# A change to a kernel

A Trainium2 kernel in Tile for eight cores. Each change is traced through the code before it is run; then its result is given, and at the end why.

## The inputs

From the reference program:

~~~python
D_MODEL = 1024
BATCH = 1
SEQ = 512
DEPTH = 2
HEAD_DIM = 64
NSA_Q_HEADS = 6
NSA_KV_HEADS = 2
NSA_HPG = NSA_Q_HEADS // NSA_KV_HEADS
NSA_WIDTH = NSA_Q_HEADS * HEAD_DIM
N_BRANCH = 3
NSA_KV_COLS = N_BRANCH * 2 * NSA_KV_HEADS * HEAD_DIM
CMP_BLOCK = 32
CMP_STRIDE = 16
CMP_HIDDEN = 64
SEL_BLOCK = 64
SEL_TOP_N = 16
WINDOW = 512
FORCE_SCORE = 1.0e4
GLA_HEADS = 6
GLA_DK = 32
GLA_DV = 64
GLA_WIDTH = GLA_HEADS * GLA_DV
GLA_GATE_RANK = 16
GLA_GATE_NORM = 16.0
GLA_CHUNK = 64
POOL_WINDOWS = (2, 4, 8, 16)
POOL_GROUPS = 4
POOL_GROUP = 64
POOL_WIDTH = POOL_GROUPS * POOL_GROUP
MIX_WIDTH = NSA_WIDTH + GLA_WIDTH + POOL_WIDTH
SPLIT_SIZES = (NSA_WIDTH, NSA_KV_COLS, NSA_Q_HEADS * N_BRANCH,
               GLA_HEADS * GLA_DK, GLA_HEADS * GLA_DK, GLA_WIDTH, GLA_GATE_RANK, GLA_WIDTH,
               POOL_WIDTH)
P_IN = sum(SPLIT_SIZES)
D_FF = 4 * D_MODEL
ROPE_THETA = 500000.0
ROPE_DIM = HEAD_DIM // 4
Q_BLOCK = 128
SEL_Q_BLOCK = 32
LN_EPS = 1e-5
def setup_float32(seed: int = 0) -> dict:
    key = jax.random.key(0)
    ks = jax.random.split(key, 20)
    L, D = DEPTH, D_MODEL
    nrm = lambda k, shape, s: jax.random.normal(k, shape, jnp.float32) * s
    return {
        "x": nrm(ks[0], (BATCH, SEQ, D), 1.0),
        "w_in": nrm(ks[1], (L, D, P_IN), D ** -0.5),
        "cmp_pos": nrm(ks[2], (L, 2, CMP_BLOCK, HEAD_DIM), 0.1),
        "cmp_w1": nrm(ks[3], (L, 2, CMP_BLOCK * HEAD_DIM, CMP_HIDDEN), (CMP_BLOCK * HEAD_DIM) ** -0.5),
        "cmp_w2": nrm(ks[4], (L, 2, CMP_HIDDEN, HEAD_DIM), CMP_HIDDEN ** -0.5),
        "gla_w_gate2": nrm(ks[5], (L, GLA_GATE_RANK, GLA_HEADS * GLA_DK), GLA_GATE_RANK ** -0.5),
        "gla_b_gate": nrm(ks[6], (L, GLA_HEADS * GLA_DK), 0.01),
        "gla_norm_g": 1.0 + nrm(ks[7], (L, GLA_WIDTH), 0.02),
        "pool_w": nrm(ks[8], (L, POOL_GROUPS, POOL_GROUP, POOL_GROUP), POOL_GROUP ** -0.5),
        "pool_scale": 1.0 + nrm(ks[9], (L, POOL_WIDTH), 0.02),
        "w_out": nrm(ks[10], (L, MIX_WIDTH, D), MIX_WIDTH ** -0.5 * DEEPNORM_BETA),
        "ln1_g": 1.0 + nrm(ks[11], (L, D), 0.02),
        "ln1_b": nrm(ks[12], (L, D), 0.02),
        "w_up": nrm(ks[13], (L, D, D_FF), D ** -0.5),
        "w_down": nrm(ks[14], (L, D_FF, D), D_FF ** -0.5 * DEEPNORM_BETA),
        "ln2_g": 1.0 + nrm(ks[15], (L, D), 0.02),
        "ln2_b": nrm(ks[16], (L, D), 0.02),
    }
def setup_float32(seed=0):
    import zlib
    import numpy as np
    out = dict(_drawn_inputs(seed))
    spreads = {}
    factors = {'cmp_pos': 6.798,
     'gla_w_gate2': 2.845,
     'gla_b_gate': 8.0,
     'gla_norm_g': 8.0,
     'pool_scale': 8.0}
    for name, (base, spread) in spreads.items():
        noise = np.random.default_rng([zlib.crc32(name.encode()), seed]).standard_normal(out[name].shape)
        drawn = base * np.exp(spread * noise) if base else spread * noise
        out[name] = __import__('jax').numpy.asarray(drawn.astype(out[name].dtype))
    for name, factor in factors.items():
        out[name] = (out[name] * factor).astype(out[name].dtype)
    return out
def setup_inputs():
    return {k: jnp.asarray(v).astype(jnp.bfloat16) for k, v in setup_float32(0).items()}
~~~

## The kernel

This version passes the check below. Parts that the changes do not touch are left out, as marked.

~~~python
import ml_dtypes
import numpy as np
import concourse.bass as bass
import concourse.tile as tile
from concourse import mybir
AF = mybir.ActivationFunctionType
ALU = mybir.AluOpType
AX = mybir.AxisListType
BF = mybir.dt.bfloat16
F32 = mybir.dt.float32
G8 = [list(range(8))]
NEG = -1.0e30
ALPHA = (2 * 2) ** 0.25
C8 = ("core_a", "core_b", "hbm")
O_Q, O_KV, O_GATE, O_GQ, O_GK, O_GV, O_GLR, O_GOG, O_PU, P_IN = (
    0, 384, 1152, 1170, 1362, 1554, 1938, 1954, 2338, 2594)
def input_shard_spec():
    return {
        "x": (None, C8, None),
        "w_up": (None, None, C8),
        "w_down": (None, C8, None),
    }
def _tables():
    offs, foffs = {}, {}
    cols, fcols = [], []
    for r in range(8):
        parts = {}
        i64 = np.arange(64)
        pos = 64 * r + i64
        parts["ident"] = np.eye(128)
        perm = np.zeros((128, 128))
        for g in range(2):
            for d in range(8):
                perm[g * 64 + d, g * 64 + d + 8] = 1
                perm[g * 64 + d + 8, g * 64 + d] = 1
        parts["perm"] = perm
        inv = 500000.0 ** (-np.arange(8) * 2.0 / 16)
        ang = pos[None, :] * inv[:, None]
        cos = np.ones((64, 64))
        sin = np.zeros((64, 64))
        cos[0:8] = np.cos(ang)
        cos[8:16] = np.cos(ang)
        sin[0:8] = -np.sin(ang)
        sin[8:16] = np.sin(ang)
        cos, sin = np.tile(cos, (2, 1)), np.tile(sin, (2, 1))
        parts["cosk"], parts["sink"] = cos, sin
        parts["cosq"], parts["sinq"] = cos * 0.125, sin * 0.125
        nsel = np.zeros((128, 128))
        nsel[0, 0:64] = nsel[1, 64:128] = 1
        parts["nsel"] = nsel
        parts["i2"] = np.tile(np.eye(64), (2, 1))
        n = np.arange(32)
        cm = np.where((16 * n[None, :] + 31 <= pos[:, None]) & (n[None, :] < 31), 0.0, NEG)
        parts["cmask"] = np.tile(cm, (2, 1))
        tri = np.where(i64[:, None] <= i64[None, :], 1.0, 0.0)
        parts["triu"] = np.tile(tri / 16, (2, 1))
        parts["tril"] = np.tile((1 - tri) / 16, (2, 1))
        parts["caus"] = np.tile(tri, (2, 1))
        parts["one16"] = np.full((128, 1), 1.0 / 16)
        blk = np.zeros((128, 3))
        for hh in range(3):
            blk[32 * hh:32 * hh + 32, hh] = 1
        parts["blk"] = blk
        ao = np.zeros((128, 4, 64))
        ah = np.zeros((128, 4, 64))
        for g, w in enumerate((2, 4, 8, 16)):
            for i in range(64):
                t = 64 * r + i
                cnt = min(t + 1, w)
                for s in range(max(0, t - w + 1), t + 1):
                    if s >= 64 * r:
                        ao[(g // 2) * 64 + s - 64 * r, g, i] += 1.0 / cnt
                    else:
                        ah[(r - 1) * 16 + (s - 64 * (r - 1) - 48), g, i] += 1.0 / cnt
                ao[(g // 2) * 64 + i, g, i] -= 1.0
        parts["aown"], parts["ahalo"] = ao.reshape(128, 256), ah.reshape(128, 256)
        sel = np.zeros((128, 4, 64))
        for q in range(4):
            for rr in range(8):
                for a in range(16):
                    sel[rr * 16 + a, q, 32 * (q // 2) + 2 * a + q % 2] = 1
        parts["sel"] = sel.reshape(128, 256)
        parts["ai"] = np.eye(128) * ALPHA
        key = np.arange(512)
        mask = np.where(key[None, :] <= pos[:, None], 0.0, NEG)
        parts["mask"] = np.tile(mask, (2, 1))
        o = 0
        for k, v in parts.items():
            offs[k] = (o, o + v.shape[1])
            o += v.shape[1]
        cols.append(np.concatenate(list(parts.values()), axis=1))
        fp = {}
        fp["npm"] = -0.5 * np.kron(np.ones((2, 2)), np.eye(64))
        fp["pm"] = 0.5 * np.kron(np.ones((2, 2)), np.eye(64))
        tp = np.zeros((128, 8))
        tp[8, r:] = -1.0e4
        for c2 in range(8):
            for c1 in range(8):
                if c1 < c2 < r:
                    tp[c2, c1] = 1.0
        fp["tp"] = tp
        fp["valid"] = np.tile((pos >= 31).astype(np.float64)[:, None], (2, 1))
        o = 0
        for k, v in fp.items():
            foffs[k] = (o, o + v.shape[1])
            o += v.shape[1]
        fcols.append(np.concatenate(list(fp.values()), axis=1))
    return (np.stack(cols).astype(ml_dtypes.bfloat16), offs,
            np.stack(fcols).astype(np.float32), foffs)
def kernel(tc, ins, outs):
    nc = tc.nc
    PE, V, A, P, SY = nc.tensor, nc.vector, nc.scalar, nc.gpsimd, nc.sync
    out = outs[0]
    ctab, CO, ftab, FO = _tables()
    ncol, nfcol = ctab.shape[2], ftab.shape[2]
    ct_d = nc.inline_tensor(ctab, name="ctab")
    ft_d = nc.inline_tensor(ftab, name="ftab")
    A.preload_act_table_set("natural_log_exp_and_others")
    pid = SY.partition_id()
    SYNC = mybir.DependencyInfo(mybir.DependencyClass.Sync, mybir.DependencyReason.DATA)
    from contextlib import ExitStack
    ET = mybir.EngineType
    with ExitStack() as es:
        es.enter_context(tc.manual_schedule(engines={ET.PE, ET.Activation, ET.DVE, ET.SP}))
        cp = es.enter_context(tc.tile_pool(name="const", bufs=1))
        wp = es.enter_context(tc.tile_pool(name="wts", bufs=1))
        sp = es.enter_context(tc.tile_pool(name="work", bufs=1))
        psS = es.enter_context(tc.tile_pool(name="psS", bufs=1, space=bass.MemoryType.PSUM))
        psA = es.enter_context(tc.tile_pool(name="psA", bufs=3, space=bass.MemoryType.PSUM))
        psO = es.enter_context(tc.tile_pool(name="psO", bufs=2, space=bass.MemoryType.PSUM))
        def pa(shape, dt=F32, name="a"):
            return psA.tile(shape, dt, name=name, tag="a")
        def po_(shape, dt=F32, name="o"):
            return psO.tile(shape, dt, name=name, tag="o")
        def ps_(i, shape, dt=F32, name="s"):
            return psS.tile(shape, dt, name=f"{name}{i}", tag=f"s{i}")
        def mm(o, l, r, start, stop):
            return PE.matmul(o, l, r, start=start, stop=stop, skip_group_check=True)
        issued = []
        depth = [4]
        def load(o, i, after=None, small=False):
            d = SY.dma_start(out=o, in_=i)
            if after is not None:
                tc.add_manual_dep(d.ins, after.ins.name, SYNC, reason="pace")
            if small:
                return d
            if len(issued) >= depth[0]:
                tc.add_manual_dep(d.ins, issued[-depth[0]].ins.name, SYNC, reason="pace")
            issued.append(d)
            return d
        xo = cp.tile([64, 1024], BF, name="xo")
        load(xo[:], ins["x"][0])
        cst = cp.tile([128, ncol], BF, name="cst")
        nearly = CO["nsel"][0]
        def C(k):
            a, b = CO[k]
            return cst[:, a:b]
        fst = cp.tile([128, nfcol], F32, name="fst")
        def FC(k):
            a, b = FO[k]
            return fst[:, a:b]
        W = [{}, {}]
        def small_loads(l):
            w = W[l]
            w["posn"] = cp.tile([64, 64], BF, name=f"posn{l}")
            w["w2k"] = cp.tile([128, 64], BF, name=f"w2k{l}")
            w["w2a"] = cp.tile([17, 192], BF, name=f"w2a{l}")
            w["ngt"] = cp.tile([128, 192], BF, name=f"ngt{l}")
            w["wpbd"] = cp.tile([128, 2, 128], BF, name=f"wpbd{l}")
            V.memset(w["wpbd"][:], 0.0)
            w["psc"] = cp.tile([2, 128], BF, name=f"psc{l}")
            w["vec"] = cp.tile([128, 2], F32, name=f"vec{l}")
            w["cx"] = cp.tile([64, 2, 10, 16], BF, name=f"cx{l}")
            for k in ("ln1", "ln2"):
                rows = l == 1 and k == "ln2"
                w[k] = [cp.tile([128, 512], BF, name=f"{k}g{l}"), cp.tile([128 if rows else 2, 512], BF, name=f"{k}b{l}")]
            res = [(w["posn"][:], ins["cmp_pos"][l].rearrange("k j d -> (k j) d")),
                   (w["w2a"][0:16], ins["gla_w_gate2"][l]),
                   (w["w2a"][16:17], ins["gla_b_gate"][l:l + 1, :]),
                   (w["w2k"][:], ins["cmp_w2"][l].rearrange("k h d -> (k h) d"))]
            res.append((w["psc"][:], ins["pool_scale"][l].rearrange("(c p) -> c p", p=128)))
            for g in range(2):
                res.append((w["ngt"][64 * g:64 * g + 64, :],
                            ins["gla_norm_g"][l, 192 * g:192 * g + 192].partition_broadcast(64)))
            for b in range(2):
                res.append((w["wpbd"][64 * b:64 * b + 64, :, 64 * b:64 * b + 64],
                            ins["pool_w"][l].rearrange("(h b) c d -> b c h d", b=2)[b]))
            for k in ("ln1", "ln2"):
                for t, x in zip(w[k], "gb"):
                    v = ins[f"{k}_{x}"][l].rearrange("(n c) -> n c", n=2)
                    if t.shape[0] == 2:
                        res.append((t[:], v))
                    else:
                        for nh in range(2):
                            res.append((t[64 * nh:64 * nh + 64, :], v[nh].partition_broadcast(64)))
            return res
        def mixer_loads(l):
            w = W[l]
            r = ins["w_in"][l].rearrange("(k p) n -> p k n", p=128)
            w["kv"] = wp.tile([128, 8, 512], BF, name="kvw")
            w["kv0"] = wp.tile([128, 8, 256], BF, name="kvw0")
            w["rA"] = wp.tile([128, 8, 802], BF, name="rwA")
            w["q"] = wp.tile([128, 8, 384], BF, name="qw")
            w["rC"] = wp.tile([128, 8, 640], BF, name="rwC")
            w["w1"] = wp.tile([64, 2, 32, 64], BF, name="w1")
# ... lines 206 to 210 left out
            for i in range(2):
                for h in range(0, 32, 16):
                    c.append((w["w1"][:, i, h:h + 16], ins["cmp_w1"][l, i].rearrange("(j d) h -> d j h", d=64)[:, h:h + 16]))
            c += [(w["rC"][:, k:k + 2, :], r[:, k:k + 2, O_GOG:P_IN]) for k in range(0, 8, 2)]
            return a, b, c
        def load_wo(l, after=None, small=()):
            wo = W[l]["wo"] = wp.tile([128, 8, 1024], BF, name="wo")
            w_out = ins["w_out"][l]
            big = []
            for c in (6, 7):
                big.append((wo[:, c, :], w_out[128 * c:128 * c + 128, :]))
            for base, row in ((0, 0), (3, 384)):
                big.append((wo[:, base, :], w_out[row:row + 128, :]))
                big.append((wo[:, base + 1, :], w_out[row + 192:row + 320, :]))
                big.append((wo[0:64, base + 2, :], w_out[row + 128:row + 192, :]))
                big.append((wo[64:128, base + 2, :], w_out[row + 320:row + 384, :]))
            interleave(big, small, after)
        def load_ffn(l, after=None):
            wu = W[l]["wu"] = wp.tile([128, 8, 512], BF, name="wu")
            for k in range(0, 8, 4):
                load(wu[:, k:k + 4, :], ins["w_up"][l].rearrange("(k p) n -> p k n", p=128)[:, k:k + 4, :], after)
        def load_wd(l, after=None):
            wd = W[l]["wd"] = wp.tile([128, 4, 1024], BF, name="wd")
            for k in range(0, 4, 2):
                load(wd[:, k:k + 2, :], ins["w_down"][l].rearrange("(k p) n -> p k n", p=128)[:, k:k + 2, :], after)
        def interleave(big, small, after=None):
            small = list(small)
            for d, s_ in big:
                load(d, s_, after)
                if small:
                    load(*small.pop(0), after, True)
            for d, s_ in small:
                load(d, s_, after, True)
# ... lines 244 to 247 left out
        interleave(ml[0][0][:2], [])
        load(cst[:, 0:nearly], ct_d[bass.ds(pid, 1), :, 0:nearly].rearrange("o p c -> (o p) c"))
        interleave(ml[0][0][2:], [])
        load(cst[:, nearly:ncol], ct_d[bass.ds(pid, 1), :, nearly:ncol].rearrange("o p c -> (o p) c"))
        load(fst[:], ft_d[bass.ds(pid, 1), :, :].rearrange("o p c -> (o p) c"))
        ident = C("ident")
        ones = cp.tile([128, 256], BF, name="ones")
        V.memset(ones[:], 1.0)
        eps6 = cp.tile([128, 1], F32, name="eps6")
        V.memset(eps6[:], 1e-6)
        eps5 = cp.tile([128, 1], F32, name="eps5")
        V.memset(eps5[:], 1e-5)
        vp = cp.tile([128, 2, 65], BF, name="vp")
        V.memset(vp[:], 1.0)
        glrA = cp.tile([17, 64], BF, name="glrA")
        V.memset(glrA[:], 1.0)
        vpad = cp.tile([128, 2, 3, 64], BF, name="vpad")
        V.memset(vpad[:], 0.0)
        vc = cp.tile([32, 2, 65], BF, name="vc")
        V.memset(vc[:], 1.0)
        KA = [cp.tile([128, 2, 512], BF, name=f"KA{g}") for g in range(2)]
        mo = CO["mask"][0]
        kcA = [cp.tile([128, 32], BF, name=f"kcA{g}") for g in range(2)]
        qab = cp.tile([128, 2, 3, 64], BF, name="qab")
        V.memset(kcA[0][0:64, :], 0.0)
        V.memset(kcA[1][64:128, :], 0.0)
        qbd = cp.tile([96, 2, 3, 64], BF, name="qbd")
        V.memset(qbd[:], 0.0)
        blg = cp.tile([9, 192], F32, name="blg")
        V.memset(blg[:], 1.0)
        hT = sp.tile([128, 8, 64], BF, name="hT")
        for hf in range(2):
            ptx = pa([128, 4, 64], BF, "ptx")
            for c in range(4):
                cc_ = hf * 4 + c
# ... lines 283 to 287 left out
        def turn_small(l):
            w = W[l]
            cx = w["cx"]
            ppos = po_([64, 64], BF, "ppos")
            PE.transpose(ppos[:], w["posn"][:], ident[0:64, 0:64])
            A.copy(cx[:, :, 8:10, :], ppos[:].rearrange("p (k u j) -> p k u j", k=2, u=2))
            vec = w["vec"]
            pvt = po_([128, 2], BF, "pvt")
            PE.transpose(pvt[:], w["psc"][:], ident[0:2, 0:2])
            A.copy(vec[:], pvt[:])
        def busy(n):
            t = ps_(2, [128, 256], F32, "busy")
            for _ in range(n):
                mm(t[:], ones[:, 0:128], ones[:], True, True)
        def layer_norm(pz, gb, write):
            st = sp.tile([128, 2, 6], F32, name="lnst")
            for i in range(2):
                V.bn_stats(st[:, i, :], pz[i][:])
            mv = sp.tile([128, 2], F32, name="lnmv")
            V.bn_aggr(mv[:], st[:].rearrange("p a b -> p (a b)"))
            busy(6)
            pm = po_([128, 2], F32, "pm")
            mm(pm[:, 0:1], FC("npm"), mv[:, 0:1], True, True)
            V.scalar_tensor_tensor(mv[:, 1:2], mv[:, 0:1], mv[:, 0:1], mv[:, 1:2], op0=ALU.mult, op1=ALU.add)
            mm(pm[:, 1:2], FC("pm"), mv[:, 1:2], False, True)
            va = sp.tile([128, 2], F32, name="lnva")
            wz = [sp.tile([128, 256], BF, name=f"wz{i}") for i in range(2)]
            zn = [sp.tile([128, 256], BF, name=f"zn{i}") for i in range(2)]
            def shift(i):
                V.scalar_tensor_tensor(wz[i][:], pz[i][:], pm[:, 0:1], gb[0][:, 256 * i:256 * i + 256], op0=ALU.add, op1=ALU.mult)
            V.tensor_scalar(va[:, 0:1], pm[:, 0:1], pm[:, 0:1], pm[:, 1:2], op0=ALU.mult, op1=ALU.subtract)
            A.activation(va[:, 0:1], va[:, 0:1], AF.Ln, scale=-1.0, bias=eps5[:])
            A.activation(va[:, 1:2], va[:, 0:1], AF.Exp, scale=-0.5)
            shift(0)
            shift(1)
            if write is None:
                for i in range(2):
                    V.scalar_tensor_tensor(zn[i][:], wz[i][:], va[:, 1:2], gb[1][:, 256 * i:256 * i + 256], op0=ALU.mult, op1=ALU.add)
                return zn
            pt = [po_([128, 2, 128], F32, "lnpt"), pa([128, 2, 128], F32, "lnpt")]
            for i in range(2):
                for j in range(2):
                    c = 128 * (2 * i + j)
                    mm(pt[i][:, j, :], gb[1][:, c:c + 128], C("nsel")[0:2, :], j == 0, False)
            busy(8)
            for i in range(2):
                V.tensor_scalar(zn[i][:], wz[i][:], va[:, 1:2], None, op0=ALU.mult)
                for j in range(2):
                    mm(pt[i][:, j, :], zn[i][:, j * 128:(j + 1) * 128], ident, False, True)
                write(i, pt[i], A if i == 0 else V)
            return zn
        def bc3(ap, p):
            return ap.unsqueeze(1).to_broadcast([p, 3, 64])
        for l in range(2):
            w = W[l]
            kvw, kvw0, rA, rC, qw = w["kv"], w["kv0"], w["rA"], w["rC"], w["q"]
            def kproj(dst, wt, o):
                for k in range(8):
                    mm(dst, wt[:, k, o:o + 128], hT[:, k, :], k == 0, k == 7)
            nsa = sp.tile([128, 3, 64], F32, name="nsa")
            nsb = sp.tile([128, 3, 64], BF, name="nsb")
            sg = sp.tile([128, 201], F32, name="sg")
            gates = sg[:, 192:201].rearrange("p (h b) -> p h b", b=3)
            def keys(br, g):
                return kcA[g][:] if br == 0 else KA[g][:, br - 1, :]
            def score_tile(br, i, S):
                if i < 2:
                    return mm(S, qab[:, i, 0:2, :], keys(br, i), br > 0 or i == 0, True)
                for g in range(2):
                    m_ = mm(S[64 * g:64 * g + 64], qab[:, g, 2, :], keys(br, g), br > 0, True)
                return m_
            def attend12(hooks):
                nm = [sp.tile([128, 3], F32, name=f"nm{b}") for b in range(2)]
                pr_ = [[sp.tile([128, 512], BF, name=f"pr{b}{i}") for i in range(3)] for b in range(2)]
                pT = [[sp.tile([128, 4, 128], BF, name=f"pT{b}{i}") for i in range(3)] for b in range(2)]
                S = [[None] * 3 for _ in range(2)]
                tp_, ob = {}, {}
                def score(b, i):
                    S[b][i] = ps_(i, [128, 512], F32, "S")
                    return score_tile(b + 1, i, S[b][i][:])
                def top(b, i):
                    V.tensor_reduce(nm[b][:, i:i + 1], S[b][i][:], axis=AX.X, op=ALU.max, negate=True)
                def expo(b, i):
                    A.activation(pr_[b][i][:], S[b][i][:], AF.Exp, bias=nm[b][:, i:i + 1])
                def turn(b, i):
                    t = tp_[b, i] = pa([128, 4, 128], BF, "pt")
                    for j in range(4):
                        PE.transpose(t[:, j, :], pr_[b][i][:, j::4], ident)
                def evac(b, i, eng):
                    if eng is A:
                        A.copy(pT[b][i][:], tp_[b, i][:])
                    else:
                        V.tensor_copy(pT[b][i][:], tp_[b, i][:])
                def pv(b, part):
                    if part == 0:
                        ob[b] = po_([128, 3, 65], F32, "ob")
                    o = ob[b]
                    for hh in ((0, 1) if part == 0 else (2,)):
                        for j in range(4):
                            for g in range(2):
                                lhs = pT[b][g][:, j, 64 * hh:64 * hh + 64] if hh < 2 else pT[b][2][:, j, 64 * g:64 * g + 64]
                                mm(o[64 * g:64 * g + 64, hh, :], lhs, Vg[:, b, j, g, :], j == 0 and hh == 0, j == 3)
                h = list(hooks) + [()] * 8
                def hook(n):
                    for f in h[n]:
                        f()
# ... lines 394 to 449 left out
            def neg_max0(S):
                nm = sp.tile([128, 3], F32, name="nm")
                dg = sp.tile([128, 3, 128], BF, name="dg")
                V.tensor_reduce(nm[:], S[:], axis=AX.X, op=ALU.max, negate=True)
                for i in range(3):
                    V.tensor_scalar(dg[:, i, :], ident, nm[:, i:i + 1], None, op0=ALU.mult)
                return dg
            def attend0(dg, between):
                o = po_([128, 3, 65], F32, "ob")
                pt = sp.tile([32, 6, 64], BF, name="pt0")
                st = pa([32, 6, 64], F32, "st")
                mm(st[:, 0:3, :], kcA[0][:], qab[:, 0], True, False)
                mm(st[:, 3:6, :], kcA[1][:], qab[:, 1], False, False)
# ... lines 463 to 471 left out
            def gated(br, o, first, last):
                rl = sp.tile([128, 3], F32, name="rl", bufs=2)
                V.reciprocal(rl[:], o[:, :, 64])
                gs = sp.tile([128, 3], F32, name="gs", bufs=2)
                V.tensor_tensor(gs[:], rl[:], gates[:, :, br], op=ALU.mult)
                if first:
                    V.tensor_tensor(nsa[:], o[:, :, 0:64], gs[:].unsqueeze(2).to_broadcast([128, 3, 64]), op=ALU.mult)
                    return
                for h in range(3):
                    V.scalar_tensor_tensor((nsb if last else nsa)[:, h, :], o[:, h, 0:64], gs[:, h:h + 1], nsa[:, h, :],
                                           op0=ALU.mult, op1=ALU.add)
            mixT = sp.tile([128, 8, 64], BF, name="mixT")
            def to_mix(src, base):
                pt0 = po_([128, 128], BF, "tm0")
                pt1 = pa([64, 128], BF, "tm1")
                PE.transpose(pt0[:], src[:, 0:128], ident)
                PE.transpose(pt1[:], src[:, 128:192], ident)
                A.copy(mixT[:, base:base + 2, :], pt0[:].rearrange("p (g t) -> p g t", g=2))
                V.tensor_copy(mixT[0:64, base + 2, :], pt1[:, 0:64])
                V.tensor_copy(mixT[64:128, base + 2, :], pt1[:, 64:128])
            st_ = {}
            def keep(name, o):
                t = st_[name] = sp.tile([128, 3, 65], F32, name=name)
                A.copy(t[:], o[:])
            Vg = sp.tile([128, 2, 4, 2, 65], BF, name="Vg")
            cg = sp.tile([128, 8, 20], BF, name="cg")
            halo = sp.tile([128, 256], BF, name="halo")
            dsg = sp.tile([96, 8, 128], BF, name="dsg")
            with tc.collective(replica_groups=G8, shared_outs=[
                    KA[0][0:64], KA[1][64:128], Vg[:], cg[:], dsg[:], blg[0:8, :], halo[:]], sems=4) as cc:
                sems = list(cc.sems)
                bcast = cc.remote_dma_broadcast_einops
                pk = pa([128, 2, 64], F32, "pk")
                kproj(pk[:, 0, :], kvw, 0)
                kproj(pk[:, 1, :], kvw, 256)
                kraw = sp.tile([128, 2, 64], BF, name="kraw")
# ... lines 508 to 513 left out
                A.copy(vp[:, :, 0:64], pv[:].rearrange("p (g d) -> p g d", g=2))
                pr = pa([128, 2, 64], F32, "pr")
                mm(pr[:], C("perm"), kraw[:], True, True)
                kr1 = sp.tile([128, 2, 64], BF, name="kr1")
                kr2 = sp.tile([128, 2, 64], BF, name="kr2")
                V.tensor_tensor(kr1[:], kraw[:], C("cosk").unsqueeze(1).to_broadcast([128, 2, 64]), op=ALU.mult)
                V.tensor_tensor(kr2[:], pr[:], C("sink").unsqueeze(1).to_broadcast([128, 2, 64]), op=ALU.mult)
                kpay = sp.tile([128, 2, 64], BF, name="kpay")
# ... lines 522 to 533 left out
                for g in range(2):
                    s = slice(64 * g, 64 * g + 64)
                    n_kv += bcast(KA[g][s], kpay[s], remote_sem=sems[0], repeat="R p b t -> S p b (R t)")
                for b in range(2):
                    n_kv += bcast(Vg[:, b].rearrange("p j g d -> p j (g d)"),
                                  vp[64 * b:64 * b + 64].rearrange("p g d -> p (g d)"),
                                  remote_sem=sems[0], repeat="R (a j) c -> S (R a) j c", sizes=dict(j=4, a=16))
                nn = {}
                kn = sp.tile([128, 192], BF, name="kn")
                cx, vec = w["cx"], w["vec"]
                gk = sp.tile([64, 192], BF, name="gk")
                e1 = sp.tile([96, 2, 64], BF, name="e1")
                e2 = sp.tile([96, 2, 64], BF, name="e2")
                kend = sp.tile([128, 96], BF, name="kend")
                blast = sp.tile([1, 192], F32, name="blast")
                def h_ck():
                    pkc_ = pa([128, 2, 64], F32, "pkc_")
                    kproj(pkc_[:, 0, :], kvw0, 0)
                    kproj(pkc_[:, 1, :], kvw0, 128)
                    craw = st_["craw"] = sp.tile([128, 64], BF, name="craw")
                    A.copy(craw[:], pkc_[:, 0, :])
                    for g in range(2):
                        s = slice(64 * g, 64 * g + 64)
                        A.copy(cx[:, 1, 4 * g:4 * g + 4, :], pkc_[s, 1, :].rearrange("p (n j) -> p n j", j=16))
                def h_crope():
                    pr = pa([128, 64], F32, "pr")
                    mm(pr[:], C("perm"), st_["craw"][:], True, True)
                    cr1 = sp.tile([128, 64], BF, name="cr1")
                    cr2 = sp.tile([128, 64], BF, name="cr2")
                    V.tensor_tensor(cr1[:], st_["craw"][:], C("cosk"), op=ALU.mult)
                    V.tensor_tensor(cr2[:], pr[:], C("sink"), op=ALU.mult)
                    for g in range(2):
                        s = slice(64 * g, 64 * g + 64)
                        V.tensor_tensor(cx[:, 0, 4 * g:4 * g + 4, :].rearrange("p n j -> p (n j)"), cr1[s], cr2[s], op=ALU.add)
                def gl_proj():
                    pgl = po_([16, 64], F32, "pgl")
                    for k in range(8):
                        mm(pgl[:], rA[:, k, O_GLR - O_GATE:O_GLR - O_GATE + 16], hT[:, k, :], k == 0, k == 7)
                    A.copy(glrA[0:16, :], pgl[:])
                def g_proj():
                    pn = pa([128, 2, 192], F32, "pn")
                    qk = rA[:, :, O_GQ - O_GATE:O_GV - O_GATE].rearrange("p k (t h c) -> p k h t c", t=2, h=2)
                    o = O_GV - O_GATE
# ... lines 577 to 592 left out
                def g_gate():
                    plog = po_([64, 192], F32, "plog")
                    mm(plog[:], glrA[:], w["w2a"][:], True, True)
                    ab = sp.tile([64, 192], F32, name="ab")
                    A.activation(ab[:], plog[:], AF.Abs)
                    mn = sp.tile([64, 192], F32, name="mn")
                    V.tensor_scalar(mn[:], plog[:], 0.0, None, op0=ALU.min)
                    st_["mn"], st_["ab"] = mn, ab
                def g_gate2():
                    A.activation(st_["ab"][:], st_["ab"][:], AF.Exp, scale=-1.0)
                def g_gate3():
                    ab = st_["ab"]
                    A.activation(ab[:], ab[:], AF.Ln, bias=1.0)
                    V.tensor_tensor(gk[:], st_["mn"][:], ab[:], op=ALU.subtract)
                def g_cum():
# ... lines 608 to 614 left out
                    e3 = sp.tile([128, 96], BF, name="e3")
# ... lines 616 to 620 left out
                def g_state():
                    pd = po_([96, 2, 64], F32, "pd")
                    for hg in range(2):
                        for hh in range(3):
                            mm(pd[32 * hh:32 * hh + 32, hg, :], kend[:, 32 * hh:32 * hh + 32], vpad[:, hg, hh, :], True, True)
                    dsp = sp.tile([96, 128], BF, name="dsp")
                    A.copy(dsp[:], pd[:].rearrange("p a b -> p (a b)"))
                    nn["s"] = bcast(blg[0:8, :], blast[:], remote_sem=sems[2], repeat="R p f -> S (R p) f")
                    nn["s"] += bcast(dsg[:], dsp[:], remote_sem=sems[2], repeat="R p f -> S p R f")
                qraw = sp.tile([128, 3, 64], BF, name="qraw")
                def q_proj():
                    pq = pa([128, 3, 64], F32, "pq")
                    for h in range(3):
                        for k in range(8):
                            for g in range(2):
                                mm(pq[64 * g:64 * g + 64, h, :], qw[:, k, 192 * g + 64 * h:192 * g + 64 * h + 64], hT[:, k, :], k == 0, k == 7)
                    A.copy(qraw[:], pq[:])
                def q_rope():
                    qr1 = sp.tile([128, 3, 64], BF, name="qr1")
                    qr2 = sp.tile([128, 3, 64], BF, name="qr2")
                    V.tensor_tensor(qr1[:], qraw[:], bc3(C("cosq"), 128), op=ALU.mult)
                    pr = pa([128, 3, 64], F32, "pr")
                    mm(pr[:], C("perm"), qraw[:], True, True)
                    V.tensor_tensor(qr2[:], pr[:], bc3(C("sinq"), 128), op=ALU.mult)
                    for g in range(2):
                        s = slice(64 * g, 64 * g + 64)
                        V.tensor_tensor(qab[s, g, :, :], qr1[s], qr2[s], op=ALU.add)
                def put_masks():
                    for g in range(2):
                        lo = slice(64, 128) if g == 0 else slice(0, 64)
                        V.tensor_copy(qab[lo, g, :, :], C("i2")[lo, :].unsqueeze(1).to_broadcast([64, 3, 64]))
                        for b in range(2):
                            if b == 0:
                                V.tensor_copy(KA[g][lo, b, :], cst[lo, mo:mo + 512])
                            else:
                                A.copy(KA[g][lo, b, :], cst[lo, mo:mo + 512])
                        V.tensor_copy(kcA[g][lo, :], C("cmask")[lo, :])
                def pg_mm():
                    pg = st_["pg"] = pa([96, 2, 2, 64], BF, "pg")
                    for t in range(2):
                        PE.transpose(pg[:, t].rearrange("p h c -> p (h c)"), kn[:, 96 * t:96 * t + 96], ident)
                def pg_out():
                    pg = st_["pg"]
                    for hh in range(3):
                        t = slice(32 * hh, 32 * hh + 32)
                        V.scalar_tensor_tensor(qbd[t, :, hh, :], pg[t, 0], 32.0 ** -0.5, e1[t], op0=ALU.mult, op1=ALU.mult)
                    kinv = st_["kinv"] = sp.tile([96, 2, 64], BF, name="kinv")
                    V.tensor_tensor(kinv[:], pg[:, 1], e2[:], op=ALU.mult)
                def h_pc():
                    pc = pa([128, 2, 10], F32, "pc")
                    for u_ in range(2):
                        for j in range(16):
                            for kv in range(2):
                                mm(pc[64 * kv:64 * kv + 64, u_, :], w["w1"][:, kv, u_ * 16 + j, :], cx[:, kv, :, j], j == 0, j == 15)
                    cpay = sp.tile([128, 20], BF, name="cpay")
                    A.copy(cpay[:], pc[:].rearrange("p a b -> p (a b)"))
                    nn["c"] = bcast(cg[:], cpay[:], remote_sem=sems[1], repeat="R p f -> S p R f")
                u = sp.tile([128, 128], BF, name="u")
                gsb = sp.tile([128, 201], F32, name="gsb")
                silu = sp.tile([128, 192], BF, name="silu")
                def h_pu():
                    pu = pa([128, 128], F32, "pu")
                    for k in range(8):
                        for hf in range(2):
                            mm(pu[64 * hf:64 * hf + 64, :], hT[:, k, :], rC[:, k, 384 + 128 * hf:384 + 128 * hf + 128], k == 0, k == 7)
                    A.copy(u[:], pu[:])
                    n = bcast(halo[:, 0:128], u[48:64, :], remote_sem=sems[3], repeat="R a c -> S (R a) c")
                    n += bcast(halo[:, 128:256], u[112:128, :], remote_sem=sems[3], repeat="R a c -> S (R a) c")
                    nn["h"] = n
                def h_pgg():
                    pgg = pa([128, 201], F32, "pgg")
                    for k in range(8):
                        for hg in range(2):
                            mm(pgg[64 * hg:64 * hg + 64, 0:192], hT[:, k, :], rC[:, k, 192 * hg:192 * hg + 192], k == 0, k == 7)
                    for k in range(8):
                        for hg in range(2):
                            mm(pgg[64 * hg:64 * hg + 64, 192:201], hT[:, k, :], rA[:, k, 9 * hg:9 * hg + 9], k == 0, k == 7)
                    A.copy(gsb[:], pgg[:])
                    V.tensor_scalar(sg[:], gsb[:], -40.0, None, op0=ALU.max)
                def sg1():
                    A.activation(sg[:], sg[:], AF.Exp, scale=-1.0)
                def sg2():
                    A.activation(sg[:], sg[:], AF.Ln, bias=1.0)
                def sg3():
                    A.activation(sg[:], sg[:], AF.Exp, scale=-1.0)
                    V.tensor_scalar(gates[:, :, 0], gates[:, :, 0], FC("valid"), None, op0=ALU.mult)
                def h_pw():
                    pw = po_([96, 2, 8], F32, "pw")
                    for hg in range(2):
                        mm(pw[:, hg, :], blg[:, 96 * hg:96 * hg + 96], FC("tp")[0:9, :], hg == 0, True)
                    wgb = sp.tile([96, 2, 8], BF, name="wgb")
                    A.activation(wgb[:], pw[:], AF.Exp)
                    sb = st_["sb"] = sp.tile([96, 8, 2, 64], BF, name="sb")
                    for eng, c0, c1 in ((P, 0, 5), (V, 5, 8)):
                        eng.tensor_tensor(sb[:, c0:c1], dsg[:, c0:c1].rearrange("p c (g v) -> p c g v", g=2),
                                          wgb[:, :, c0:c1].rearrange("p g c -> p c g").unsqueeze(3).to_broadcast([96, c1 - c0, 2, 64]),
                                          op=ALU.mult)
                def h_pat():
                    pat = pa([128, 3, 64], F32, "pat")
                    for hg in range(2):
                        mm(pat[64 * hg:64 * hg + 64], st_["kinv"][:, hg, :], qbd[:, hg], True, True)
                    aT = st_["aT"] = sp.tile([128, 3, 64], BF, name="aT")
                    V.tensor_tensor(aT[:], pat[:], bc3(C("caus"), 128), op=ALU.mult)
                def h_gelu():
                    cc.wait_inc(sems[1], nn["c"], acquire=[cg[:]])
                    bs = sp.tile([128, 1], F32, name="bs")
                    cr = sp.tile([128, 2, 2, 8, 4], F32, name="cr")
# ... lines 728 to 731 left out
                    hs = sp.tile([128, 2, 32], F32, name="hs")
# ... lines 733 to 735 left out
                    x2 = sp.tile([128, 2, 32], F32, name="x2")
# ... lines 737 to 741 left out
                def ge():
                    ge1()
                    ge2()
                    ge3()
                def ge1():
                    A.activation(st_["x2"][:], st_["x2"][:], AF.Exp, scale=-1.5957691216057308)
                def ge2():
                    A.activation(st_["x2"][:], st_["x2"][:], AF.Ln, bias=1.0)
                def ge3():
                    A.activation(st_["x2"][:], st_["x2"][:], AF.Exp, scale=-1.0)
                    gl = st_["gl"] = sp.tile([128, 2, 32], BF, name="gl")
                    V.tensor_tensor(gl[:], st_["x2"][:], st_["hs"][:], op=ALU.mult)
                def h_kc():
                    gl = st_["gl"]
                    pkc = pa([128, 32], F32, "pkc")
                    for g in range(2):
                        mm(pkc[64 * g:64 * g + 64, :], w["w2k"][0:64, :], gl[0:64, g, :], True, True)
                    for g in range(2):
                        s = slice(64 * g, 64 * g + 64)
                        A.copy(kcA[g][s, :], pkc[s, :])
                    pvc = po_([32, 2, 64], F32, "pvc")
                    for g in range(2):
                        mm(pvc[:, g, :], gl[64:128, g, :], w["w2k"][64:128, :], g == 0, True)
                    A.copy(vc[:, :, 0:64], pvc[:])
                def h_state():
                    pst = pa([96, 128], F32, "pst")
                    for c in range(8):
                        mm(pst[:], ident[0:96, 0:96], st_["sb"][:, c].rearrange("p g v -> p (g v)"), c == 0, c == 7)
                    s1 = st_["s1"] = sp.tile([96, 2, 64], BF, name="s1")
                    A.copy(s1[:], pst[:].rearrange("p (g v) -> p g v", g=2))
                def h_gla():
                    s1 = st_["s1"]
                    pgo = st_["pgo"] = pa([128, 3, 64], F32, "pgo")
                    for hg in range(2):
                        s = slice(64 * hg, 64 * hg + 64)
                        for hh in range(3):
                            mm(pgo[s, hh, :], st_["aT"][:, hh, :], vpad[:, hg, hh, :], hh == 0, False)
                            mm(pgo[s, hh, :], qbd[:, hg, hh, :], s1[:, hg, :], False, True)
                    sq = st_["sq"] = sp.tile([128, 3, 64], F32, name="sq")
                    A.activation(sq[:], pgo[:], AF.Square)
                def gla_sum():
                    sq = st_["sq"]
                    gs_ = st_["gs_"] = sp.tile([128, 3, 64], F32, name="gsil")
                    ss = st_["ss"] = sp.tile([128, 3], F32, name="ss")
                    V.tensor_reduce(ss[:], sq[:], axis=AX.X, op=ALU.add)
                    pgs = sp.tile([128, 3, 64], F32, name="pgs")
                    A.copy(pgs[:], st_["pgo"][:])
                    P.tensor_tensor(gs_[:], pgs[:], silu[:].rearrange("p (h v) -> p h v", h=3), op=ALU.mult)
                def gla_rstd():
                    ss = st_["ss"]
                    A.activation(ss[:], ss[:], AF.Ln, bias=eps6[:], scale=1.0 / 64)
                    A.activation(ss[:], ss[:], AF.Exp, scale=-0.5)
                def gla_out():
                    ss = st_["ss"]
                    gob = st_["gob"] = sp.tile([128, 192], BF, name="gob")
                    V.tensor_tensor(gob[:].rearrange("p (h v) -> p h v", h=3), st_["gs_"][:],
                                    ss[:].unsqueeze(2).to_broadcast([128, 3, 64]), op=ALU.mult)
                def h_silu():
                    P.tensor_tensor(silu[:], gsb[:, 0:192], sg[:, 0:192], op=ALU.mult)
                    P.tensor_tensor(silu[:], silu[:], w["ngt"][:], op=ALU.mult)
                def h_pool1():
                    cc.wait_inc(sems[3], nn["h"], acquire=[halo[:]])
                    pp = pa([128, 2, 64], F32, "pp")
                    aown = C("aown").rearrange("p (g i) -> p g i", g=4)
                    ahalo = C("ahalo").rearrange("p (g i) -> p g i", g=4)
                    for g in range(4):
                        hf, gp = g // 2, 64 * (g % 2)
                        mm(pp[gp:gp + 64, hf, :], u[:, gp:gp + 64], aown[:, g, :], True, False)
                        mm(pp[gp:gp + 64, hf, :], halo[:, hf * 128 + gp:hf * 128 + gp + 64], ahalo[:, g, :], False, True)
                    pl = st_["pl"] = sp.tile([128, 2, 64], BF, name="pl")
                    A.copy(pl[:], pp[:])
                def h_pool2():
                    pp2 = pa([128, 2, 64], F32, "pp2")
                    for hf in range(2):
                        mm(pp2[:, hf, :], w["wpbd"][:, hf, :], st_["pl"][:, hf, :], hf == 0, True)
                    for hf in range(2):
                        A.activation(mixT[:, 6 + hf, :], pp2[:, hf, :], AF.Copy, scale=vec[:, hf:hf + 1])
                def wo_mm(c, last, hfs=(0, 1)):
                    py = st_["py"]
                    for hf in hfs:
                        for nh in range(2):
                            o = nh * 512 + hf * 256
                            mm(py[hf][64 * nh:64 * nh + 64, :], mixT[:, c, :], w["wo"][:, c, o:o + 256], False, last)
                def h_res():
                    py = st_["py"] = [ps_(i, [128, 256], F32, "py") for i in range(2)]
                    for c in range(8):
                        nh, j = c // 4, c % 4
                        mm(py[j // 2][64 * nh:64 * nh + 64, (j % 2) * 128:(j % 2) * 128 + 128], hT[:, c, :], C("ai"), j % 2 == 0, False)
                def fill():
                    busy(2)
                def seq(*f):
                    return lambda: [x() for x in f]
                def h_wait_s():
                    cc.wait_inc(sems[2], nn["s"], acquire=[dsg[:], blg[0:8, :]])
                    h_pw()
                def h_s0():
                    S0 = po_([128, 3, 32], F32, "S0")
                    for i in range(3):
                        score_tile(0, i, S0[:, i, :])
                    st_["dg0"] = neg_max0(S0)
                def wait_kv():
                    cc.wait_inc(sems[0], n_kv, acquire=[KA[0][0:64], KA[1][64:128], Vg[:]])
                def run(*fs):
                    for f in fs:
                        f()
                if l == 0:
                    run(q_proj, q_rope, put_masks)
                    busy(4)
                    turn_small(0)
                    wait_kv()
                    attend12(((), (), (), (), (gl_proj,), (g_gate, h_ck), (g_gate2, h_crope), ()))
                    run(g_gate3, g_proj, h_pc, g_cum)
                    busy(3)
                    run(pg_mm, g_state, pg_out, h_gelu)
                    busy(4)
                    run(h_pgg, ge1, h_pu, h_pat, sg1, ge2, sg2, ge3, h_res)
                    busy(3)
                    run(h_wait_s, sg3, fill, h_kc)
                else:
                    run(q_proj, gl_proj, q_rope, g_gate, g_gate2, h_ck, h_crope)
                    wait_kv()
                    attend12(((g_proj, g_gate3), (h_pc,), (g_cum,), (pg_mm, g_state, h_pu), (h_gelu,), (ge, pg_out, h_pgg), (h_wait_s, sg1), (h_pat, h_kc, fill, h_s0)))
                    run(sg2, sg3, h_res, h_state, h_pool1)
                h_silu()
                gated(1, st_["o1"], True, False)
                if l == 0:
                    busy(2)
                    h_s0()
                    busy(4)
                    h_state()
                gated(2, st_["o2"], False, False)
                busy(1)
                o0 = attend0(st_["dg0"], seq(h_gla, h_pool1) if l == 0 else seq(h_gla, h_pool2))
                gla_sum()
                busy(2)
                if l == 0:
                    h_pool2()
                gla_rstd()
                gated(0, o0, False, True)
                gla_out()
                busy(1)
                wo_mm(6, False)
                wo_mm(7, False)
                busy(l)
                to_mix(nsb[:].rearrange("p h d -> p (h d)"), 0)
                to_mix(st_["gob"], 3)
                for c in (0, 1, 2):
                    wo_mm(c, False)
            for hf in range(2):
                for c in (3, 4, 5):
                    wo_mm(c, c == 5, (hf,))
            h1T = sp.tile([128, 2, 8, 32], BF, name="h1T")
            def put_h1(i, pt, eng):
                for nh in range(2):
                    c = nh * 4 + 2 * i
                    dst = h1T[:, :, c:c + 2, :].rearrange("p f j t -> p j f t")
                    src = pt[:, :, 64 * nh:64 * nh + 64].rearrange("p j (f t) -> p j f t", f=2)
                    if eng is A:
                        A.copy(dst, src)
                    else:
                        V.tensor_copy(dst, src)
            layer_norm(st_["py"], w["ln1"], put_h1)
            h1g = [sp.tile([128, 8, 8, 32], BF, name=f"h1g{hf}") for hf in range(2)]
            with tc.collective(replica_groups=G8, shared_outs=[h1g[0][:], h1g[1][:]], sems=2) as cc:
                sems = list(cc.sems)
                incs = [cc.remote_dma_broadcast_einops(
                    h1g[hf][:].rearrange("p r c t -> p r (c t)"), h1T[:, hf].rearrange("p c t -> p (c t)"),
                    remote_sem=sems[hf], repeat="R p f -> S p R f") for hf in range(2)]
                for hf in range(2):
                    cc.wait_inc(sems[hf], incs[hf], acquire=[h1g[hf][:]])
            busy(13)
            wu = w["wu"]
            pz = [ps_(i, [128, 256], F32, "pz") for i in range(2)]
            for c in range(8):
                nh, j = c // 4, c % 4
                for hf in range(2):
                    p0 = 64 * nh + 32 * hf
                    mm(pz[j // 2][p0:p0 + 32, (j % 2) * 128:(j % 2) * 128 + 128], h1T[:, hf, c, :], C("ai"), j % 2 == 0, False)
            uT = sp.tile([128, 4, 2, 256], BF, name="uT")
            first = None
            for hf in range(2):
                for f in range(4):
                    pf = pa([128, 256], F32, "pf")
                    for c in range(8):
                        m_ = mm(pf[:], wu[:, c, f * 128:f * 128 + 128], h1g[hf][:, :, c, :], c == 0, c == 7)
                        first = first or m_
                    rl_ = sp.tile([128, 256], BF, name="relu", bufs=2)
                    A.activation(rl_[:], pf[:], AF.Relu)
                    V.tensor_tensor(uT[:, f, hf, :], rl_[:], rl_[:], op=ALU.mult)
            if l == 0:
                depth[0] = 3
                interleave(ml[1][0], [], first)
                interleave(ml[1][1], sm1[:5], first)
            wd = w["wd"]
            part = sp.tile([128, 4, 1024], BF, name="part")
            rq = sp.tile([128, 4, 1024], BF, name="rq")
            with tc.collective(replica_groups=G8, shared_outs=[rq[:, q] for q in range(4)], sems=4) as cc:
                sems = list(cc.sems)
                incs = []
                for q in range(4):
                    for nh in range(2):
                        pf = pa([128, 512], F32, "pf") if nh == 0 else po_([128, 512], F32, "pf")
                        for f in range(4):
                            m_ = mm(pf[:], uT[:, f, q // 2, q % 2::2], wd[:, f, nh * 512:nh * 512 + 512], f == 0, f == 3)
                        if nh == 0:
                            A.copy(part[:, q, 0:512], pf[:])
                        else:
                            V.tensor_copy(part[:, q, 512:1024], pf[:])
                    incs.append(cc.remote_dma_broadcast_einops(
                        rq[:, q, :], part[:, q, :], remote_sem=sems[q],
                        rearrange="R (S a) c -> S (R a) c", sizes=dict(a=16)))
                if l == 0:
                    depth[0] = 4
                    interleave(ml[1][2], [], m_)
                    depth[0] = 3
                for q in range(4):
                    cc.wait_inc(sems[q], incs[q], acquire=[rq[:, q]])
            sel = C("sel").rearrange("p (q i) -> p q i", q=4)
            for q in range(4):
                if q > 0:
                    busy((0, 3, 3, 4)[q])
                if l == 0 and q == 2:
                    turn_small(1)
                for hf in range(2):
                    for nh in range(2):
                        o = nh * 512 + hf * 256
                        m_ = mm(pz[hf][64 * nh:64 * nh + 64, :], sel[:, q, :], rq[:, q, o:o + 256], False, q == 3)
            if l == 0:
                hT = sp.tile([128, 8, 64], BF, name="hT")
                def put_h(i, pt, eng):
                    dst = hT[:].rearrange("p (n i j) t -> p i j n t", n=2, i=2)[:, i]
                    src = pt[:].rearrange("p j (n t) -> p j n t", n=2)
                    if eng is A:
                        A.copy(dst, src)
                    else:
                        V.tensor_copy(dst, src)
                layer_norm(pz, w["ln2"], put_h)
                busy(3)
            else:
                fin = layer_norm(pz, w["ln2"], None)
        fing = [sp.tile([128, 8, 256], BF, name=f"fing{i}") for i in range(2)]
        ov = out[0].rearrange("(r t) (n f c) -> f n t r c", t=64, n=2, f=2)
        with tc.collective(replica_groups=G8, shared_outs=[fing[0][:], fing[1][:]], sems=2) as cc:
            sems = list(cc.sems)
            incs = []
            for i in range(2):
                incs.append(cc.remote_dma_broadcast_einops(fing[i][:], fin[i][:], remote_sem=sems[i], repeat="R p f -> S p R f"))
            for i in range(2):
                cc.wait_inc(sems[i], incs[i], acquire=[fing[i][:]])
        for i in range(2):
            for nh in range(2):
                (SY if nh == 0 else A).dma_start(out=ov[i, nh], in_=fing[i][64 * nh:64 * nh + 64])
~~~

## The check

Each version is built for the chip and then run in the instruction-level simulator with its race detector on. The run must end, and the outputs must be finite and agree with the reference within bounds. A version can fail by a data race, a semaphore race, a deadlock, NaN or inf, wrong values, a read of memory that it has not written, or a refusal by the build. The simulator fills memory that was never written with NaN and refuses most reads of bytes that still belong to an earlier tile. Tile gives a tile its slot at its first write; tiles of one tag take their slots in the order in which the code first writes them, while other ready work may be reordered; a deadlock over slots is found when the kernel is built. The race detector takes semaphore waits and drains, with what follows from them, as order. Queue order serves between TensorE's matmuls and transposes, except in the row-tile case below; on another engine it does not order a compute instruction's write after an earlier compute instruction's read, whatever the distance. It also counts as data races, when nothing orders them, two engines on one PSUM bank and 32-partition quadrant, reads included; two matmuls from different row tiles of one tiling mode into one bank and quadrant; and two Pool instructions in which different Q7 cores both read or both write the same 16 partitions, the cores being counted from each operand's start partition. A wait on an engine's compute instruction covers its earlier compute instructions. Most reads of SBUF or PSUM bytes last written under another tensor's name are refused, padding included.

## Change 1, to the kernel above

~~~diff
--- before.py
+++ after.py
@@ -3,6 +3,7 @@
 import concourse.bass as bass
 import concourse.tile as tile
 from concourse import mybir
+from concourse.libnrt import PhysicalAddress, get_dma_mask_from_physical, logical_to_physical_core_id
 AF = mybir.ActivationFunctionType
 ALU = mybir.AluOpType
 AX = mybir.AxisListType
@@ -983,11 +984,20 @@
         ov = out[0].rearrange("(r t) (n f c) -> f n t r c", t=64, n=2, f=2)
         with tc.collective(replica_groups=G8, shared_outs=[fing[0][:], fing[1][:]], sems=2) as cc:
             sems = list(cc.sems)
-            incs = []
-            for i in range(2):
-                incs.append(cc.remote_dma_broadcast_einops(fing[i][:], fin[i][:], remote_sem=sems[i], repeat="R p f -> S p R f"))
-            for i in range(2):
-                cc.wait_inc(sems[i], incs[i], acquire=[fing[i][:]])
+            for arm in tc.SwitchCoreId([mybir.EngineType.Pool]):
+                rank = arm.logical % 8
+                parity = arm.node_id_4 & 1
+                root = logical_to_physical_core_id(arm.logical - rank, parity, trn_type="TRN2")
+                to = PhysicalAddress.from_phys(root)
+                mask = get_dma_mask_from_physical(arm.pa.phys, root)
+                for i in range(2):
+                    cc.remote_dma(fing[i][:, rank, :], fin[i][:], remote_sem=sems[i], pid=to.pnc, routing_id=arm.pa.rid,
+                                  dma_engine_mask=mask)
+                if rank == 0:
+                    n = sum(bin(get_dma_mask_from_physical(logical_to_physical_core_id(arm.logical + r, parity, trn_type="TRN2"), root)).count("1")
+                            for r in range(8))
+                    for i in range(2):
+                        cc.wait_inc(sems[i], n, acquire=[fing[i][:]])
         for i in range(2):
             for nh in range(2):
                 (SY if nh == 0 else A).dma_start(out=ov[i, nh], in_=fing[i][64 * nh:64 * nh + 64])
~~~

### Trace

1. The diff, hunk by hunk.
   - Import hunk: brings in `PhysicalAddress`, `get_dma_mask_from_physical` and `logical_to_physical_core_id`. It touches no memory.
   - Tail hunk: replaces the two `remote_dma_broadcast_einops` calls and the two unconditional `cc.wait_inc` calls with a per-core switch on Pool. It touches `fing[0]`, `fing[1]` (each [128, 8, 256] bf16), `fin[0]`, `fin[1]` (each [128, 256] bf16) and `sems[0]`, `sems[1]`. No PSUM bank, pool tag or tile shape changes. The four output `dma_start` lines stay as they were, outside the switch.

2. Shapes and dtype. `fin` is the list `zn` that `layer_norm(pz, w["ln2"], None)` returns, with tiles of [128, 256] bf16. The destination `fing[i][:, rank, :]` picks one of eight rows and is [128, 256] bf16, 512 bytes per partition. Rank 0 writes elements 0..255, rank 3 writes 768..1023 and rank 7 writes 1792..2047. The slices are disjoint and end exactly at 2048 elements. Dim 0 remains the partition, so no later dim steps partitions. Shapes close.

3. Space. `fing` was already two tiles of 4096 bytes per partition. Nothing grows.

4. Target of the writes. `rank = arm.logical % 8`, so `arm.logical - rank` is the group's rank 0. For logical 5 the rank is 5 and the base is 0; for logical 0 both are 0. `root` is the physical id of that base core, and `pid=to.pnc` names it. Every arm, rank 0's included, therefore sends its `fin[i]` to one core's `fing[i]`. The old call had `repeat="R p f -> S p R f"`, in which S ranged over all eight receivers. The receiver set shrinks from eight cores to one.

5. Semaphore count: can rank 0's threshold be short or too large? Each sender uses `mask = get_dma_mask_from_physical(arm.pa.phys, root)`. The waiter sums the one-bits of the same function over r = 0..7, with sender `arm.logical + r`, the same `parity` and the same `root`. In the arm of rank 0, `arm.logical` is the base, so the eight terms are the eight senders. The Trainium skill states that each participating DMA engine posts a strongly ordered +1 after its data, which fits one increment per set mask bit. Whether `remote_dma` adds exactly that is builder behaviour not printed. Nothing printed contradicts the sum; `sems[0]` and `sems[1]` each get one transfer per sender, so two in-flight payloads do not share one count.

6. Is `parity` the same for all? It comes from `arm.node_id_4 & 1`, a property of the node, and all eight ranks of G8 sit on one chip. The mapping of `arm.pa` itself is not printed, so no fault is drawn from it.

7. Ordering of the source. `fin[i]` is written by V in `scalar_tensor_tensor` at the end of `layer_norm`. The Pool `remote_dma` reads `fin[i][:]`, which Tile tracks as a read and puts behind V's semaphore. This closes as a data race.

8. Rank 0's receive. `cc.wait_inc(sems[i], n, acquire=[fing[i][:]])` runs on Pool before the output DMAs on SY and A read `fing[i]`. The acquire is the tracked write of `fing[i]`, and the DMAs follow it. On rank 0 all 2048 columns of each tile are filled by eight senders, itself included, so its result equals the old one.

9. Ranks 1 to 7. The block `if rank == 0:` holds both waits, so seven arms have no acquire. Who writes `fing[i]` there? Local engines: no printed line in the kernel writes `fing` locally. Remote senders: by step 4 all of them address root. Its own send also goes to root's copy. So on rank 1, neither `fing[0]` nor `fing[1]` receives a single byte.

10. Do those cores read it? The line `(SY if nh == 0 else A).dma_start(out=ov[i, nh], in_=fing[i][64 * nh:64 * nh + 64])` is outside the switch and runs on every core. For i = 0, nh = 0 on rank 1, it reads partitions 0..63, 4096 bytes each, of `fing[0]`; the trips (0,1), (1,0) and (1,1) read the rest. All four sources are unwritten on seven cores.

11. Could earlier data stand in those bytes? `fing0` and `fing1` are tags of their own in `sp` with `bufs=1`, first used after the layer loop. No earlier tile carries that name. The bytes are either never written (NaN in the simulator) or last written under another name, which is refused. Either way the read is not a legal one.

12. Could the reads be harmless because only core 0's `out` is compared? No line shown says which core's output is compared, but the check lists a read of memory that the version has not written as a failure by itself. If the copy does go through, seven outputs hold NaN, which would show as a non-finite result if they are examined. A pass would need both to be ignored.

13. Deadlock: do seven arms without a wait leave anyone hanging? Rank 0 waits only for sends that every arm issues unconditionally before its `if`. The others have nothing to wait for. No cycle appears.

14. Weighing. The sends, slices and counts on rank 0 hold together. The fault certain on every schedule is the read of `fing` on ranks 1 to 7 by output DMAs that were left unconditional after their writers were removed. The forecast is a failure by reading never-written memory, with NaN in the output as the nearest alternative, and a pass only if the other cores' tail is disregarded.

Verdict before the run: it reads memory that it has not written, or goes out of bounds (chance of passing: 24 in 100).

### Result

The version read memory that it had not written, or went out of bounds.

~~~text
concourse.bass_interp.WorkerFailure: Worker process crashed during simulation: 2 (exit code 1), 3 (exit code 1), 4 (exit code 1), 5 (exit code 1), 6 (exit code 1), 8 (exit code 1)
Worker 2 raised RuntimeError: Attempt to read data for sbuf tensor fing0_2409 (id: 269) accessed memory that's uninitialized
(The other workers' errors are in this exception's `raised`, and on stderr.)
~~~

## Trying a fix

Steps 9 and 10 found this fault: the message names `fing0`, the tile the unconditional output `dma_start` reads on cores to which nothing was sent. Only rank 0's arm has a filled buffer, so its copies can run there, on Pool, the engine the switch covers.

~~~diff
--- before.py
+++ after.py
@@ -999,5 +999,5 @@
                     for i in range(2):
                         cc.wait_inc(sems[i], n, acquire=[fing[i][:]])
-        for i in range(2):
-            for nh in range(2):
-                (SY if nh == 0 else A).dma_start(out=ov[i, nh], in_=fing[i][64 * nh:64 * nh + 64])
+                    for i in range(2):
+                        for nh in range(2):
+                            P.dma_start(out=ov[i, nh], in_=fing[i][64 * nh:64 * nh + 64])
~~~

Only rank 0 now reads `fing`, and each copy, traced in the arm that announces `n`, waits for that arm's count before reading all eight slices. Shapes and space stay as they were. The new risks are a Pool copy inside an arm, an increment per transfer other than the mask's bit count, and a check that looks at `out` on the other seven cores, which is now unwritten there. The last weighs most. Chance of passing: 62 in 100.

The patched version passed the check.

The run confirms that copies confined to rank 0's arm end the uninitialized read, and that an `out` left unwritten on seven cores is accepted; the patched version was not run on a chip. The patch cures the fault and keeps the gather to one core. It gives up the four copies' issue from SY and A; the full output on the seven other cores was already lost with the change itself. It adds no `cc.wait_inc`.

## Why change 1 failed

The deciding rule comes from the check: memory that the version never wrote may not be read. Before the change, `repeat="R p f -> S p R f"` pushed every slice to all eight receivers, so each core had a filled `fing[i]` for its own unconditional output copies to read.

The refusal described here is the simulator's; without it seven cores would copy whatever bytes stood in `fing` to their output.

The trace in hindsight. Steps 9 and 10 decided it, and both hold.

Step 8 is false in "runs on Pool before the output DMAs": `cc.wait_inc` by default executes nothing and holds no engine; later accesses of its `acquire` buffers wait.

Step 13 is false in "The others have nothing to wait for": after the join a dependent waits for the largest count over the arms, n, and the join pads the other arms up to it. No hang follows from that.

Step 6 guessed "all eight ranks of G8 sit on one chip", which no line prints. Step 5 is false in "two in-flight payloads do not share one count": the payloads of all eight senders share each semaphore, which is harmless because the wait is for their full sum. Step 5 also left the increment per mask bit to the builder; the patched version ran to its end with the sum as written.

On step 11, the message calls the memory uninitialized, which fits its first case. The patched version settles the question of step 12: seven cores may leave `out` unwritten, but the read itself is refused.

To carry over. When an all-to-all push becomes a gather to one core, check every later read of the destination that still runs on all cores. A count padded at the join does not show that any bytes arrived on that core.
